# A change to a kernel

A Trainium2 kernel in raw Bass. Each change is traced through the code before it is run; then its result is given, and at the end why.

## The inputs

From the reference program:

~~~python
D_MODEL = 1024
BATCH = 1
SEQ = 256
DEPTH = 1
MEM_LEN = 256
DA_HEADS = 8
DA_DK = D_MODEL // (2 * DA_HEADS)
DA_DV = 2 * DA_DK
Q_BLOCK = 128
RET_HEADS = 4
RET_DV = D_MODEL // RET_HEADS
RET_DK = RET_DV // 2
RET_CHUNK = 128
MEM_HEADS = 4
MEM_DH = D_MODEL // MEM_HEADS
N_BRANCH = 3
BRANCH_W = D_MODEL
N_GROUPS = 4
EXPERTS_PER_GROUP = 4
N_EXPERTS = N_GROUPS * EXPERTS_PER_GROUP
EXPERT_TOPK = 2
D_FF_EXPERT = D_MODEL // 2
DEEPNORM_ALPHA = (2.0 * DEPTH) ** 0.25
DEEPNORM_BETA = (8.0 * DEPTH) ** -0.25
EPS = 1e-5
SPLIT_SIZES = (DA_HEADS * 2 * DA_DK, DA_HEADS * 2 * DA_DK, DA_HEADS * DA_DV,
               RET_HEADS * RET_DK, RET_HEADS * RET_DK, RET_HEADS * RET_DV, RET_HEADS * RET_DV,
               MEM_HEADS * MEM_DH, N_BRANCH * D_MODEL)
SPLIT_POINTS = tuple(int(v) for v in np.cumsum(SPLIT_SIZES)[:-1])
IN_WIDTH = int(sum(SPLIT_SIZES))
VALUE_SLOTS = (2, 5)
_first_inputs = first_inputs
_narrow_inputs = first_inputs
DEPTH_2 = 2
BLOCK = 128
def setup_inputs(seed=0):
    out = dict(first_inputs(seed))
    for name, value in second_inputs(seed + 1).items():
        if name != "x":
            out[name + "_2"] = value
    return out
def setup_inputs(seed=0):
    import zlib
    import numpy as np
    out = dict(_drawn_inputs(seed))
    spreads = {}
    factors = {}
    for name, (base, spread) in spreads.items():
        noise = np.random.default_rng([zlib.crc32(name.encode()), seed]).standard_normal(out[name].shape)
        drawn = base * np.exp(spread * noise) if base else spread * noise
        out[name] = __import__('jax').numpy.asarray(drawn.astype(out[name].dtype))
    for name, factor in factors.items():
        out[name] = (out[name] * factor).astype(out[name].dtype)
    return out
~~~

## The kernel

This version passes the check below. Parts that the changes do not touch are left out, as marked.

~~~python
from contextlib import ExitStack
from dataclasses import dataclass
from typing import Any
import numpy as np
import concourse.bass as bass
from concourse import mybir
F32 = mybir.dt.float32
F32R = mybir.dt.float32r
I32 = mybir.dt.int32
U32 = mybir.dt.uint32
ALU = mybir.AluOpType
ACT = mybir.ActivationFunctionType
AX = mybir.AxisListType
P = 128
D = 1024
KT = D // P
T = 256
TB = T // P
PANEL = 512
SLOT = KT * PANEL
# ... lines 21 to 24 left out
BANKS = 8
# ... lines 26 to 34 left out
assert FF1 == PANEL
# ... lines 36 to 53 left out
def shape_constants():
# ... lines 55 to 73 left out
    for g, w in enumerate(POOL_W):
        r = w // 2
        lo, hi = np.maximum(t - r, 0), np.minimum(t + r + 1, T)
        m = ((t[:, None] >= lo[None]) & (t[:, None] < hi[None])) / (hi - lo)[None] - np.eye(T)
# ... lines 78 to 81 left out
SPLIT = ("da_k", "da_v", "gate1", "m_k", "m_v", "branch1", "gate2", "branch2", "w_o")
TURNED = ("da_v", "m_v")
SPLIT_OF = {"da_k": "x", "da_v": "x", "gate1": "x_late", "gate2": "x_late", "m_k": "mem", "m_v": "mem",
            "branch1": "yret", "branch2": "ymem", "w_o": "merged"}
# ... lines 86 to 88 left out
    for before, n in zip(jobs, jobs[1:]):
        if steps[n][1] not in SPLIT:
            continue
        where = before
        while steps[where - 1][0] in ("ret_score", "mem_score") and steps[before][1] not in TURNED:
            where -= 1
        at.setdefault(where, []).append(("stage",) + steps[n][1:])
    out = []
    for n, q in enumerate(steps):
        out += at.get(n, []) + [q]
    return out
def norm_steps(a, last=()):
    turns = [("ln_turn", a, i) for i in range(4)]
    return turns[:2] + list(last) + turns[2:], [("ln_back", a, i) for i in range(4)]
def mixer1_steps():
    def gemms(name, *jobs):
        return [("gemm", name, i) for i in jobs]
    def splits(name, *parts):
        return [("split", name, i) for i in parts]
# ... lines 108 to 114 stand in the diff
        if h:
            s += [("da_norm", h - 1, 0)]
        s += [fill.pop(0), ("da_turn", h, 0)] + ada(2 + h) + [("da_out", h, 0)]
    s += [("ret_score", 0, 0), ("da_norm", DA_H - 1, 0)]
# ... lines 119 to 137 stand in the diff
    return with_stages(s + [("turn_tok", 0, 0), ("turn_tok", 0, 1), ("rank", 0, 0), ("turn_tok", 0, 2),
                            ("turn_tok", 0, 3)])
def mixer2_steps():
    turns, back = norm_steps(1)
    s = turns + back
    s += [("gemm", "ev_q", i) for i in range(2)]
    s += [("ev_k", 0, 0), ("ev_v", 0, 0), ("gqa_score", 0, 0), ("gqa_score", 1, 0)]
    fill = [("gemm", "ev_p", 0), ("gemm", "ev_p", 1)] + [(n, i, 0) for n in ("pool", "pool_map") for i in range(2)]
    for h in range(GQA_H):
        s += fill[:1] + [("gqa_turn", h, 0)]
        del fill[:1]
        if h + 2 < GQA_H:
            s += [("gqa_score", h + 2, 0)]
        s += [("gqa_out", h, 0)]
    s += [("gemm", "ev_o", i) for i in range(3)]
    turns, back = norm_steps(2, [("gemm", "ev_o", 3)])
    return s + turns + back
def mixer3_steps():
# ... lines 156 to 171 left out
M_LOGIT, M_E, M_A, M_AT, M_OSQ, M_RSTD, M_RSQ, M_GATE, M_MERGED, M_ADA = (
# ... lines 173 to 178 left out
class Lane:
# ... lines 180 to 185 left out
    r0: int
# ... lines 187 to 201 left out
    y_hi_set: Any
    y_copied: Any
    added: Any
def build(nc, w, out):
    ctx = ExitStack()
    def sem(name):
        return ctx.enter_context(nc.semaphore(name))
    with nc.sbuf_tensor("ring_split", [P, FF_SLOTS * SLOT], F32R) as ring_split:
        pass
    ring = ctx.enter_context(nc.sbuf_tensor("ring", [P, FF_SLOTS * SLOT], F32))
    with nc.sbuf_tensor("arena_split", [P, ARENA], F32R) as arena_split:
        pass
    arena = ctx.enter_context(nc.sbuf_tensor("arena", [P, ARENA], F32))
    counts_i = ctx.enter_context(nc.sbuf_tensor("counts_i", [P, N1], I32))
    from_row = ctx.enter_context(nc.sbuf_tensor("from_row", [P, 1], U32))
    psum = ctx.enter_context(nc.psum_tensor("psum", [P, BANKS, 512], F32))
    with nc.sbuf_tensor("mixer_tiles", [P, OVER], F32) as over_mixers:
        pass
    with nc.sbuf_tensor("mixer_split", [P, OVER], F32R) as over_split:
        pass
    stage_hi = ctx.enter_context(nc.sbuf_tensor("stage_hi", [P, STAGES, 1024], F32R))
    stage_lo = ctx.enter_context(nc.sbuf_tensor("stage_lo", [P, STAGES, 1024], F32R))
# ... lines 224 to 227 left out
    with nc.sbuf_tensor("y_split", [P, TB, D], F32R) as y_split:
# ... lines 229 to 247 left out
    def bank(b, *shape):
        v = psum[:, b, :]
        return v.rearrange("p (a b) -> p a b", b=shape[1]) if shape else v
# ... lines 251 to 285 left out
    ymem, yret = memT, rg
    gate, merged = scratch(M_GATE, KT, T), scratch(M_MERGED, KT, T)
# ... lines 288 to 301 left out
    split_tiles = {"x": (xT, gate_hi, merged_lo), "x_late": (xT, late_hi, in_x), "mem": (memT, yda_hi, in_mem),
                   "yret": (yret, yda_hi, in_yret), "ymem": (ymem, yda_hi, in_mem), "merged": (merged, in_yret, merged_lo)}
# ... lines 304 to 307 left out
    s_tile, h_tile = region(R_Q, TB, PANEL), region(R_Q + 1024, TB, PANEL)
# ... lines 309 to 364 left out
    y_hi_set, y_copied, added = sem("y_hi_set"), sem("y_copied"), sem("added")
# ... lines 366 to 386 left out
    FFN_P = [min(PANEL, FFN - c) for c in range(0, FFN, PANEL)]
    feeds = [dict(pairs=[FF1] * E1, n=G1, routed=True, gain=None, weights=E1),
             dict(pairs=FFN_P, n=1, routed=False, gain=(0, 5), weights=0),
             dict(pairs=[PANEL] * (FF2 // PANEL), n=N2, routed=True, gain=(1, 5), weights=1)]
    chunks_before = pairs_before = routed_before = units_before = filled_before = 0
    for f in feeds:
# ... lines 393 to 398 left out
        f["c0"], f["p0"], f["r0"], f["u0"] = chunks_before, pairs_before, routed_before, units_before
# ... lines 400 to 404 left out
        f["ln"] = 2 * feeds.index(f)
# ... lines 406 to 410 left out
    for n, plan in enumerate(plans):
        for s in plan:
            if s[0] in ("ada", "stage", "split", "lam"):
# ... lines 414 to 426 left out
    for name, cols in (("da_q", 1024), ("da_k", 1024), ("da_v", 1024), ("r_q", 512), ("r_k", 512), ("r_v", 1024),
                       ("r_g", 1024), ("m_q", 1024), ("gate0", 1024), ("gate1", 1024), ("gate2", 1024)):
        gemm_src[name] = (w["w_in"][0], at)
        at += cols
    gemm_src["m_k"], gemm_src["m_v"] = (w["w_mem_kv"][0], 0), (w["w_mem_kv"][0], D)
# ... lines 432 to 438 left out
    token_major = ("da_v", "r_v", "m_v", "ev_p", "od_v")
    staged, split_at, last_use = {}, {}, {}
    chunk_use = []
    for q in plans[0]:
        if q[0] == "stage":
            staged[("gemm",) + q[1:]] = len(chunk_use)
            turned = q[1] in TURNED
            early = sum(1 for use in chunk_use if use[0] is w_used)
# ... lines 447 to 461 left out
    def staged_hi(q, n):
        wt = mixer_w_hi[n % HIS]
        return wt.rearrange("p a b -> p (a b)").rearrange("p (a b) -> p a b", b=PANEL) if q[1] in TURNED else wt
# ... lines 465 to 467 left out
    def cols(src, c0, n=PANEL):
# ... lines 469 to 478 left out
    def plan_loads(n, count, start=0):
        at = start
        for s in plans[n]:
            key, words = s, SLOT
            if s[0] == "gemm" and s[2] % 2 == 0:
                src, c0 = gemm_src[s[1]]
                src, free = cols(src, c0 + s[2] // 2 * PANEL), (job_done, done[("gemm", s[1], s[2] + 1)])
# ... lines 486 to 488 left out
            elif s[0] == "ada":
# ... lines 490 to 498 left out
    for n in range(3):
        plan_loads(n, SLOTS)
        f = feeds[n]
        f["main"] = Lane(0, f["at"], f["c0"], f["p0"], f["u0"], f["x0"], f["r0"], f["r0"], job_done,
                         slot_full, fills[:FF_SLOTS], chunk_hi, chunk_lo, x_hi_set, x_lo_set, silu_set, h_set,
                         h_hi_set, h_lo_set, mine_set, perm_set, spread_set, y_hi_set, y_copied, added)
        if f["routed"]:
            f["spare"] = Lane(P, 0, 0, 0, 0, 0, 0, 0, sem(f"spare_job{n}"), [sem(f"spare_full{n}_{k}") for k in range(FF_SLOTS)],
# ... lines 507 to 527 left out
    def layer_norm_scalar(act, settle, n, full, dst, then):
# ... lines 529 to 534 left out
        for half in range(2):
            b = full(("ln_turn", n, 2 * half))
            act.activation(normed[:, 0, half * PANEL:(half + 1) * PANEL], bank(b), ACT.Identity,
# ... lines 538 to 557 left out
    def ln_statistics(dve, settle, n, i, b):
        half, t = i // 2, i % 2
        settle(dve.bn_stats(bn_s[:, t, 6 * half:6 * half + 6], bank(b)))
        if half:
            dve.bn_aggr(bn_a[:, t, :], bn_s[:, t, 0:12]).then_inc(ln_stats, 1)
    def ln_rows(dve, n, full):
        dve.wait_ge(ln_stats, 2 * n + 2)
        dve.wait_ge(ln_root, n + 1)
        dve.scalar_tensor_tensor(ln_shift.unsqueeze(2), bn_a[:, :, 0:1], -1.0, bn_a[:, :, 1:2], ALU.mult,
                                 ALU.mult).then_inc(ln_shifted, 1)
        for half in range(2):
            b = full(("ln_turn", n, 2 * half + 1))
            dve.tensor_scalar(normed[:, 1, half * PANEL:(half + 1) * PANEL], bank(b), bn_a[:, 1, 0:1], bn_a[:, 1, 1:2],
                              ALU.subtract, ALU.mult).then_inc(bank_free[b], 1)
    def ln_result(dve, n, full, before, then):
        for i in range(4):
            before(i)
            b = full(("ln_back", n, i))
            dve.wait_ge(ln_out, KT * n + 2 * i + 2)
            for k in range(2 * i, 2 * i + 2):
                ins = dve.tensor_scalar(acc[:, k, :], bank(b, 2, T)[:, k % 2, :], gain_acc[:, k:k + 1],
                                        bias_acc[:, k:k + 1], ALU.mult, ALU.add)
            ins.then_inc(bank_free[b], 1)
            then(i)
        for i in range(4):
# ... lines 583 to 600 stand in the diff
        at = p % 2 if f["routed"] else t
        return slice(at * P, (at + 1) * P)
    def chunk_view(tensor, f, side, p, c):
        n = f["count"][("chunk", side, p, c)] % STAGES
        rows, width = (2, f["pairs"][p]) if side != "D" else (1, D)
        return tensor[:, n, 0:rows * width].rearrange("p (a b) -> p a b", b=width)
    def chunk_source(f, side, p, c):
        k = panel_order(f).index((side, p)) % FF_SLOTS
        rows, width = (2, f["pairs"][p]) if side != "D" else (1, D)
        words = KT * f["pairs"][p]
        return slot(k, words // width, words)[:, rows * c:rows * (c + 1), :]
    def h_point(f):
        make, split = {}, {}
        order, count, last = f["order"], f["count"], len(f["pairs"]) - 1
        for p in range(last + 1):
            make[order[count[("chunk", "U", p, 3)] + STAGES - 1]] = p
            before_turn = count[("chunk", "G", p + 1, 3 if f["routed"] else 0) if p < last
                                else ("chunk", "D", p - 1, 3)]
# ... lines 619 to 630 left out
    def _(sp):
# ... lines 632 to 641 left out
        def load(s, words, src, wait, full=slot_full):
# ... lines 643 to 645 left out
        def source(f, n, u, side, p):
# ... lines 647 to 649 left out
            elif n == 1:
                gate_w, up_w, down_w = w["ffn_w_gate_2"][0], w["ffn_w_up_2"][0], w["ffn_w_down_2"][0]
                c0 = p * PANEL
            else:
                gate_w, up_w, down_w = w["moe_w_gate_2"][0][u], w["moe_w_up_2"][0][u], w["moe_w_down_2"][0][u]
                c0 = p * PANEL
# ... lines 656 to 659 left out
        def unit_loads(f, n, lane, u):
            for k, (side, p) in enumerate(panel_order(f)):
                if u == 0 and k < FF_SLOTS and lane is f["main"]:
# ... lines 663 to 674 left out
        for n, f in enumerate(feeds):
            for k, one in enumerate(loads[n]):
                if n == 0 and k == SLOTS:
                    small_loads()
                if one is not first_panel:
                    load(*one)
            for u in range(f["n"]):
                unit_loads(f, n, f["main"], u)
            if f["routed"]:
                sp.wait_ge(*bank_through(("rank", n // 2, 0)))
                busiest = sp.value_load(counts_i[0:1, 0:1], min_val=0, max_val=T)
                with sp.If(busiest > P):
                    for u in range(f["n"]):
                        unit_loads(f, n, f["spare"], u)
                    sp.wait_ge(f["spare"].added, 4 * f["n"])
        for i in range(4):
            half, t = i // 2, i % 2
            sp.wait_ge(out_staged, i + 1)
            c = slice(half * PANEL, (half + 1) * PANEL)
# ... lines 694 to 707 left out
    def _(act):
# ... lines 709 to 720 left out
        def copy(out_, s, view, scale=1.0):
            b = full(s)
            act.activation(out_, view(b), ACT.Copy, scale=scale).then_inc(bank_free[b], 1)
        as_blocks = lambda b: bank(b, 2, T)
        def walk(plan):
            for s in plan:
                kind, a, i = s
                if kind == "stage":
                    for n, c in staged_chunks(s):
                        at, fill = panel[("gemm", a, i - i % 2)]
                        if c == 0:
                            act.wait_ge(slot_full[at], 16 * fill)
                        if s == ("stage", "gate1", 0):
# ... lines 734 to 736 left out
                        act.activation(staged_hi(s, n), staged_source(s, c, False), ACT.Copy).then_inc(w_hi_set, 1)
                    continue
                if kind == "split":
                    from_, hi, _ = split_tiles[a]
# ... lines 741 to 745 left out
                    elif a == "mem":
                        act.wait_ge(mem_in, 16)
                        act.wait_ge(*last_use["branch0"])
                    elif a == "yret":
                        act.wait_ge(ret_y, i + 1)
                        act.wait_ge(*last_use["mem"])
                    elif a == "ymem":
                        evacuated(("mem_out", i, 0))
                        act.wait_ge(*last_use["yret"])
                    else:
                        act.wait_ge(merged_set, i + 1)
                        act.wait_ge(*last_use["yret"])
                        act.wait_ge(*last_use["x_late"])
                    act.activation(hi[:, 2 * i:2 * i + 2, :], from_[:, 2 * i:2 * i + 2, :], ACT.Copy)\
                       .then_inc(in_hi_set, 1)
                    if s == ("split", "merged", 0):
                        act.dma_start(xT.rearrange("p k t -> p (k t)"), w["x"][0]).then_inc(x_again, 16)
                    continue
                if kind == "lam":
# ... lines 765 to 769 left out
                elif kind == "gemm" and a in ("da_v", "r_v", "m_v"):
                    dst = {"da_v": dav, "r_v": rv, "m_v": mv}[a]
                    copy(dst[:, i % 2, i // 2 * PANEL:(i // 2 + 1) * PANEL], s, bank)
                elif kind == "gemm" and a in ("da_q", "da_k", "m_q", "m_k", "r_q", "r_k"):
                    dst = {"da_q": daq, "da_k": dak, "m_q": mq, "m_k": mk, "r_q": rq, "r_k": rk}[a]
# ... lines 775 to 803 left out
                elif kind == "da_out":
# ... lines 805 to 807 left out
                    act.activation(osq, psum[:, b, 0:T], ACT.Square).then_inc(da_squared, 1)
                elif kind == "da_norm":
# ... lines 810 to 812 left out
                    act.activation(rstd, psum[:, b, 0:T], ACT.Sqrt, bias=eps, scale=1.0 / P).then_inc(bank_free[b], 1)
# ... lines 814 to 817 left out
                elif kind == "ret_mean":
                    act.wait_ge(ret_centred, a + 1)
                    act.activation(ret_sq, ret_o, ACT.Square).then_inc(ret_squared, 1)
                elif kind == "ret_var":
                    b = full(s)
                    act.activation(ret_stat, psum[:, b, 0:T], ACT.Sqrt, bias=eps, scale=1.0 / 256)\
# ... lines 824 to 841 left out
                elif kind == "mem_out":
                    copy(ymem[:, 2 * a:2 * a + 2, :], s, as_blocks)
                elif kind == "turn_tok":
                    copy(tok[:, i // 2, i % 2 * PANEL:(i % 2 + 1) * PANEL], s, bank)
# ... lines 846 to 861 left out
                elif kind == "ev_k":
                    b = full(s)
                    for g in range(GQA_KV):
                        for half in range(2):
                            ins = act.activation(k2[64 * half:64 * half + 64, g, :], psum[64 * g:64 * g + 64, b, 0:T],
                                                 ACT.Copy)
                    ins.then_inc(bank_free[b], 1)
                elif kind == "ev_v":
                    copy(v2, s, lambda b: psum[:, b, 0:T].rearrange("p (t c) -> p t c", c=P))
# ... lines 871 to 888 left out
                elif kind == "gqa_out":
                    p0 = 64 * (a % 2)
                    copy(mix[p0:p0 + 64, 4 + a // 2, :], s, lambda b: psum[p0:p0 + 64, b, 0:T])
                elif kind == "turn_ws":
                    copy(ws_t[:, 4 * a:4 * a + 4, :], s, lambda b: bank(b, 4, P))
                elif kind == "gemm" and a in ("od_u", "od_v"):
# ... lines 895 to 900 left out
                    else:
                        act.activation(v_tok[:, i % 2, i // 2 * PANEL:(i // 2 + 1) * PANEL], bank(b),
# ... lines 903 to 906 left out
                elif s == ("ln_turn", a, 3):
                    f = feeds[1]
                    if a == 2:
                        act.wait_ge(job_done, done[("gemm", "ev_o", 3)])
                        for q in f["order"][:EARLY]:
                            split_chunk(f, f["main"], q, 0)
                    def round_rows(i):
                        act.wait_ge(ln_out, a * KT + 2 * i + 2)
                        act.activation(x_hi[:, 2 * i:2 * i + 2, :], hT[:, 2 * i:2 * i + 2, :],
                                       ACT.Copy).then_inc(x_hi_set, 1)
# ... lines 917 to 920 left out
        def mixer_loads():
            act.wait_ge(slot_full[0], 16)
            act.dma_start(region(A_PHASE, C_PHASE), w["consts"][:, C_COMMON:C_COMMON + C_PHASE]).then_inc(phase_in, 16)
            act.dma_start(memT.rearrange("p k t -> p (k t)"), w["mem"][0]).then_inc(mem_in, 16)
# ... lines 925 to 939 left out
        def split_chunk(f, lane, q, u):
# ... lines 941 to 945 left out
                act.wait_ge(lane.full[k % FF_SLOTS],
                            16 * (lane.full0[k % FF_SLOTS] + u * len(pairs) + k // FF_SLOTS + 1))
            if n >= STAGES:
                act.wait_ge(lane.job, jobs_of(u) + f["pos"][u][f["order"][n - STAGES]])
            elif u:
                act.wait_ge(lane.job, jobs_of(u - 1) + f["pos"][u - 1][f["order"][n - STAGES]])
            act.activation(chunk_view(stage_hi, f, side, p, c), chunk_source(f, side, p, c), ACT.Copy)\
               .then_inc(lane.chunk_hi, 1)
        def unit(f, lane):
            pairs, count, width = f["pairs"], f["count"], P if f["routed"] else T
            nt, jobs_of = width // P, lambda u: unit_jobs(f, lane, u)
            make, split = h_point(f)
            def take_tokens(u, name):
                for i in range(f["x_parts"]):
                    n = KT // f["x_parts"]
                    act.wait_ge(lane.job, jobs_of(u) + f["pos"][u][(name, 2 * i + 1)])
                    src = bank(2 + i, 4, P)
                    act.activation(x_hi[:, n * i:n * i + n, 0:width], src, ACT.Copy).then_inc(lane.x_hi_set, 1)
# ... lines 964 to 976 stand in the diff
                    if count[q] == STAGES - 1 and u:
                        copy_output(u)
                    if f["routed"] or count[q] >= EARLY:
                        split_chunk(f, lane, q, u)
                    if f["routed"] and count[q] == 2 and u == 0:
                        take_tokens(u, "gather_first")
                    if q in make:
                        p = make[q]
                        act.wait_ge(lane.job, jobs + pos[("chunk", "U", p, 3)])
                        if p == 0 and u == 0 and lane is f["main"]:
                            act.wait_ge(acc_scaled, f["ln"] + 1)
                        if p0 + p:
                            act.wait_ge(lane.h_set, p0 + p)
                        g0 = 4 + p % 2 if nt == 1 else 4 if p else 0
                        act.activation(s_tile[:, 0:nt, 0:pairs[p]], psum[:, g0:g0 + nt, 0:pairs[p]], ACT.Silu)\
                           .then_inc(lane.silu_set, 1)
                    if q in split:
                        p = split[q]
                        act.wait_ge(lane.job, jobs + pos[("turn", p)])
                        t0, blocks = (6 if nt == 2 else 7), pairs[p] // P
                        for t in range(nt):
                            ins = act.activation(h_hi[:, 0:blocks, h_columns(f, p, t)],
                                                 bank(t0 + t, 4, P)[:, 0:blocks, :], ACT.Copy)
                        ins.then_inc(lane.h_hi_set, 1)
                if u < f["n"] - 1:
                    take_tokens(u, "gather")
            def tail():
                copy_output(f["n"])
            return body, tail
# ... lines 1006 to 1023 left out
    def _(dve):
# ... lines 1025 to 1034 left out
        def sum_modulation(n):
            layer, p = n // 12, n % 12
            at, fill = panel[("ada", 0, n)]
            dve.wait_ge(slot_full[at], 16 * fill)
# ... lines 1039 to 1053 left out
        def top_weights(told):
            dve.tensor_tensor(ratio, peak_2, peak_1, ALU.subtract).then_inc(route_diff, 1)
# ... lines 1056 to 1059 left out
        def clear_routes():
            settle(dve.memset(region(R_TAIL + 320, 96), 0.0))
            settle(dve.tensor_copy(counts_i[:, :], region(R_TAIL + 320, N1)))
            settle(dve.tensor_scalar(desc, iota[:, 0:N1], -1.0, float(N1), ALU.mult, ALU.add))
        def choose_units(m, b, s):
            n = (N1, N2)[m]
            logits = psum[:, b, 0:TB * (G1 + N1 if m == 0 else N2)].rearrange("p (t e) -> p t e", t=TB)
            if m == 0:
# ... lines 1068 to 1072 left out
                dve.tensor_tensor(ex_g, group, along(peak_1, G1), ALU.subtract).then_inc(route_diff, 1)
# ... lines 1074 to 1113 left out
        def add_to_result(i, gain, settled):
            if gain is None:
# ... lines 1116 to 1123 left out
        def walk(plan):
            for s in plan:
                kind, a, i = s
                if kind == "stage":
                    for n, c in staged_chunks(s):
                        dve.wait_ge(w_hi_set, n + 1)
                        dve.tensor_tensor(staged_source(s, c, True), staged_source(s, c, False),
                                          staged_hi(s, n).bitcast(F32), ALU.subtract).then_inc(w_lo_set, 1)
                elif kind == "split":
                    from_, hi, lo = (v[:, 2 * i:2 * i + 2, :] for v in split_tiles[a])
                    dve.wait_ge(in_hi_set, split_at[(a, i)])
                    dve.tensor_tensor(lo, from_, hi.bitcast(F32), ALU.subtract).then_inc(in_lo_set, 1)
                elif kind == "lam":
# ... lines 1137 to 1141 left out
                    settle(dve.tensor_tensor(neg_lam, lam_exp[:, 1:2], lam_exp[:, 0:1], ALU.subtract))
# ... lines 1143 to 1167 left out
                elif kind == "da_norm":
# ... lines 1169 to 1171 left out
                    dve.scalar_tensor_tensor(yda[:, a, :], psum[:, bo, 0:T], da_gain, rstd, ALU.mult,
# ... lines 1173 to 1178 left out
                elif kind == "ret_mean":
                    b = full(s)
                    dve.tensor_scalar(ret_stat, psum[:, b, 0:T], 1.0 / 256, None, ALU.mult).then_inc(bank_free[b], 1)
                    evacuated(s)
                    evacuated(("ret_out", a, 0))
                    dve.tensor_tensor(ret_o, ret_o, over(ret_stat, 2), ALU.subtract).then_inc(ret_centred, 1)
                elif kind == "ret_var":
# ... lines 1186 to 1189 left out
                    for k in range(1):
                        evacuated(("gemm", "r_g", a))
                        dve.tensor_tensor(yret[:, 2 * a:2 * a + 2, :], ret_o, rg[:, 2 * a:2 * a + 2, :],
# ... lines 1193 to 1201 left out
                elif kind == "gemm" and a.startswith("branch"):
# ... lines 1203 to 1205 left out
                    mg = merged[:, 2 * i:2 * i + 2, :]
# ... lines 1207 to 1224 left out
                elif kind == "ada":
# ... lines 1226 to 1259 left out
                elif s == ("gemm", "od_v", 3):
# ... lines 1261 to 1272 left out
                    for t in range(TB):
                        settle(dve.tensor_scalar(v_tok[:, t, :], v_tok[:, t, :], bn_a[:, t, 0:1], bn_a[:, t, 1:2],
                                                 ALU.subtract, ALU.mult))
# ... lines 1276 to 1295 left out
                elif kind == "rank":
                    b = full(s)
                    n = (G1, N2)[a]
                    settle(dve.tensor_copy(table[:, 0:2, 0:n], psum[:, b, 0:2 * n].rearrange("p (t e) -> p t e", e=n)))
                    settle(dve.tensor_reduce(peak[:, 0:1], psum[:, b, 2 * n:3 * n], AX.X, ALU.max))
                    dve.tensor_copy(counts_i[:, 0:1], peak[:, 0:1]).then_inc(bank_free[b], 1)
# ... lines 1302 to 1314 left out
        def write_output():
            dve.wait_ge(ln_stats, 12)
            dve.wait_ge(rows_loaded, 2 * 16)
            pieces = [(t, slice(half * PANEL, (half + 1) * PANEL), full(("ln_turn", 5, 2 * half + t)))
                      for half in range(2) for t in range(TB)]
            for t, c, b in pieces:
                dve.scalar_tensor_tensor(out_tok[:, t, c], bank(b), bn_a[:, t, 0:1], out_rows[:, 0, c], ALU.subtract,
# ... lines 1322 to 1327 left out
        def lows(f, lane, q, u):
            _, side, p, c = q
            dve.wait_ge(lane.chunk_hi, lane.c0 + u * f["chunks"] + (f["count"][q] + 1))
            dve.tensor_tensor(chunk_view(stage_lo, f, side, p, c), chunk_source(f, side, p, c),
                              chunk_view(stage_hi, f, side, p, c).bitcast(F32), ALU.subtract).then_inc(lane.chunk_lo, 1)
        def early_low(i):
            if i < EARLY:
                lows(feeds[1], feeds[1]["main"], feeds[1]["order"][i], 0)
        def rest_of_rows(i):
            dve.wait_ge(x_hi_set, feeds[1]["x0"] + i + 1)
            dve.tensor_tensor(x_lo[:, 2 * i:2 * i + 2, :], hT[:, 2 * i:2 * i + 2, :],
                              x_hi[:, 2 * i:2 * i + 2, :].bitcast(F32), ALU.subtract).then_inc(x_lo_set, 1)
        def own_places(f, lane, u):
            dve.tensor_copy(mine.unsqueeze(2), table[:, :, u:u + 1]).then_inc(lane.mine_set, 1)
            dve.wait_ge(lane.mine_set, 2 * (lane.t0 + u) + 1)
            for t in range(TB):
                ins = dve.tensor_scalar(perm[:, t, 0:P], iota[:, lane.cap0:lane.cap0 + P], mine[:, t:t + 1],
                                        mine[:, TB + t:TB + t + 1], ALU.is_equal, ALU.mult)
            ins.then_inc(lane.perm_set, 1)
        def own_weights(f, lane, u):
            k = f["weights"]
            dve.tensor_copy(mine_w[:, :, 0:k], weights[:, :, u * k:(u + 1) * k]).then_inc(lane.mine_set, 1)
        def unit(f, lane):
            pairs, count, width = f["pairs"], f["count"], P if f["routed"] else T
            nt = width // P
            make, split = h_point(f)
            def take_tokens(fill, parts):
                for i in parts:
                    n = KT // f["x_parts"]
                    dve.wait_ge(lane.x_hi_set, fill + (i + 1))
                    src = bank(2 + i, 4, P)
                    dve.tensor_tensor(x_lo[:, n * i:n * i + n, 0:width], src,
# ... lines 1360 to 1368 stand in the diff
                    add_to_result(i, f["gain"], lane.added)
            def body(u):
                pos = f["pos"][u]
                jobs, p0 = unit_jobs(f, lane, u), lane.p0 + u * len(pairs)
                fill = lane.x0 + f["x_parts"] * u
                for q in f["order"]:
                    n = count[q]
                    if f["routed"] and u and n == STAGES - 1:
                        split_output(u)
                    if f["routed"] or n >= EARLY:
                        lows(f, lane, q, u)
                    if f["routed"] and n < f["x_parts"] and u == 0:
                        take_tokens(fill, (n,))
                    if f["routed"] and u < f["n"] - 1 and lane is f["main"] and n == after_index(f):
                        dve.wait_ge(lane.job, jobs + pos[("index",)])
                        dve.tensor_copy(from_row[:, 0:1], bank(2)[:, 0:1]).then_inc(index_set, 1)
                    if n == STAGES + 3:
                        if u:
# ... lines 1387 to 1392 left out
                    if q in make:
# ... lines 1394 to 1397 left out
                        elif f["routed"]:
                            dve.wait_ge(lane.spread_set, lane.r0 + u + 1)
                        for t in range(nt):
                            s_t, u_t, h_t = (s_tile[:, t, 0:pairs[p]], psum[:, 6 + t, 0:pairs[p]],
                                             h_tile[:, t, 0:pairs[p]])
                            if f["routed"]:
                                e = p if f["weights"] > 1 else 0
                                ins = dve.scalar_tensor_tensor(h_t, s_t, own_w[:, t, e:e + 1], u_t, ALU.mult,
                                                               ALU.mult)
                            else:
                                ins = dve.tensor_tensor(h_t, s_t, u_t, ALU.mult)
                        ins.then_inc(lane.h_set, 1)
                        if p == 0 and f["routed"] and u < f["n"] - 1:
                            dve.wait_ge(lane.perm_set, lane.t0 + u + 1)
                            own_places(f, lane, u + 1)
                            own_weights(f, lane, u + 1)
                    if q in split:
                        p = split[q]
                        dve.wait_ge(lane.h_hi_set, p0 + (p + 1))
                        t0, blocks = (6 if nt == 2 else 7), pairs[p] // P
                        for t in range(nt):
                            part = h_columns(f, p, t)
                            ins = dve.tensor_tensor(h_lo[:, 0:blocks, part], bank(t0 + t, 4, P)[:, 0:blocks, :],
                                                    h_hi[:, 0:blocks, part].bitcast(F32), ALU.subtract)
# ... lines 1422 to 1431 stand in the diff
            return body, tail
        def joined(f):
            dve.wait_ge(added, 4 * (f["u0"] + f["n"]))
            own_places(f, f["spare"], 0)
            own_weights(f, f["spare"], 0)
        for n in range(3):
            f = feeds[n]
            walk(plans[n])
            if f["routed"]:
                evacuated(("rank", n // 2, 0))
                own_places(f, f["main"], 0)
                if n == 0:
                    weigh_experts(0)
                own_weights(f, f["main"], 0)
            passes(dve, n, f, unit, joined)
            dve.wait_ge(added, 4 * (f["u0"] + f["n"]))
        walk(plans[3])
    @block.tensor
    def _(pe):
# ... lines 1451 to 1457 left out
        def turn4(s, pairs):
            b = open_bank(s)
            for n, (src, col) in enumerate(pairs):
                ins = pe.transpose(psum[0:src.shape[1], b, col:col + src.shape[0]], src,
                                   ident[0:src.shape[0], 0:src.shape[0]])
            ins.then_inc(job_done, 1)
        def split_product(s):
            _, a, i = s
            _, x_hi, x_lo = split_tiles[SPLIT_OF[a]]
            if a in TURNED:
                nxt = ("gemm", a, i + 1)
                banks = [open_bank(s), open_bank(nxt)]
                for n, c in staged_chunks(s):
                    pe.wait_ge(w_lo_set, n + 1)
                    hi, lo = staged_hi(s, n), staged_source(s, c, True)
                    for t in range(TB):
                        tokens = slice(t * P, (t + 1) * P)
                        for k in range(2):
                            if i == 0 and t == 0:
                                pe.wait_ge(in_lo_set, split_at[(SPLIT_OF[a], c)])
                            for m, (wt, xt) in enumerate(((hi, x_hi), (lo, x_hi), (hi, x_lo))):
# ... lines 1479 to 1486 left out
            for m, (n, c) in enumerate(staged_chunks(s)):
                pe.wait_ge(w_lo_set, n + 1)
                hi, lo = staged_hi(s, n), staged_source(s, c, True)
                for k in range(KT):
                    if i == 0 and m == 0 and k % 2 == 0:
                        pe.wait_ge(in_lo_set, split_at[(SPLIT_OF[a], k // 2)])
                    for j, (wt, xt) in enumerate(((hi, x_hi), (hi, x_lo), (lo, x_hi))):
# ... lines 1494 to 1498 left out
        def walk(plan):
            for s in plan:
# ... lines 1501 to 1557 left out
                elif kind == "da_out":
                    evacuated(("da_turn", a, 0))
                    if a == 0:
                        for n in range(4):
                            evacuated(("gemm", "da_v", n))
                    b = open_bank(s)
                    for k in range(TB):
                        ins = pe.matmul(psum[:, b, 0:T], dav[:, k, a * P:(a + 1) * P], a_turn[:, k, :], start=(k == 0),
                                        stop=(k == TB - 1))
                    ins.then_inc(job_done, 1)
                elif kind == "da_norm":
                    pe.wait_ge(da_squared, a + 1)
                    b = open_bank(s)
                    pe.matmul(psum[:, b, 0:T], ones, osq, start=True, stop=True).then_inc(job_done, 1)
# ... lines 1572 to 1590 left out
                elif kind in ("ret_mean", "ret_var"):
                    if kind == "ret_mean":
# ... lines 1593 to 1595 left out
                    src = ret_o if kind == "ret_mean" else ret_sq
                    b = open_bank(s)
                    for k in range(2):
                        ins = pe.matmul(psum[:, b, 0:T], ones, src[:, k, :], start=(k == 0), stop=(k == 1))
                    ins.then_inc(job_done, 1)
                elif kind == "mem_score":
                    if a == 0:
                        for n in ("m_q", "m_k"):
# ... lines 1604 to 1614 left out
                elif kind == "mem_out":
                    evacuated(("mem_turn", a, 0))
                    if a == 0:
                        for n in range(4):
                            evacuated(("gemm", "m_v", n))
# ... lines 1620 to 1626 left out
                elif kind == "ln_turn":
                    half, t = i // 2, i % 2
                    src = z if a == 0 else acc
                    if a in (0, 2, 4):
                        for k in range(2):
                            evacuated(("gemm", ("w_o", "ev_o", "od_o")[a // 2], 2 * half + k))
                    else:
                        f = feeds[a // 2]
                        parts = max(2 * half + 2, min(job_bank(s), 3) + 1)
                        pe.wait_ge(added, 4 * (f["u0"] + f["n"] - 1) + parts)
                    turn4(s, [(src[:, 4 * half + k, t * P:(t + 1) * P], k * P) for k in range(4)])
# ... lines 1638 to 1642 left out
                elif kind == "logits":
# ... lines 1644 to 1647 left out
                    for t in range(TB):
                        for k in range(KT):
                            if t == 0:
                                pe.wait_ge(ln_out, 4 * a * KT + k + 1)
                            ins = pe.matmul(psum[:, b, t * n:(t + 1) * n], hT[:, k, t * P:(t + 1) * P],
# ... lines 1653 to 1657 left out
                elif kind == "rank":
# ... lines 1659 to 1662 left out
                    for c, terms in enumerate((((ustrict, 0),), ((ustrict, 1), (ones, 0)), ((ones, 0), (ones, 1)))):
                        for k, (lhs, t) in enumerate(terms):
                            ins = pe.matmul(psum[:, b, c * n:(c + 1) * n], lhs, mask[t], start=(k == 0),
                                            stop=(k == len(terms) - 1))
                    ins.then_inc(job_done, 1)
                elif kind in ("ev_k", "ev_v"):
                    at, fill = panel[("ev_k", 0, 0)]
                    pe.wait_ge(slot_full[at], 16 * fill)
                    wt = slot(at, KT, KT * 256)
                    b = open_bank(s)
                    if kind == "ev_k":
                        for k in range(KT):
                            ins = pe.matmul(psum[:, b, 0:T], wt[:, k, 0:P], hT[:, k, :], start=(k == 0),
                                            stop=(k == KT - 1))
                    else:
                        for t in range(TB):
                            for k in range(KT):
                                ins = pe.matmul(psum[:, b, t * P:(t + 1) * P], hT[:, k, t * P:(t + 1) * P],
# ... lines 1681 to 1713 left out
                elif kind == "gqa_out":
# ... lines 1715 to 1719 left out
                    for k in range(TB):
                        ins = pe.matmul(psum[p0:p0 + 64, b, 0:T], v2[:, k, c0:c0 + 64], at2[:, k, :],
# ... lines 1722 to 1738 left out
        def unit(f, lane):
            pairs, count, width = f["pairs"], f["count"], P if f["routed"] else T
            nt = width // P
            def products(dsts, lhs, rhs, first, last):
                (lhs_hi, lhs_lo), terms = lhs, []
                for n, (dst, (rhs_hi, rhs_lo)) in enumerate(zip(dsts, rhs)):
                    terms += [(dst, lhs_hi, rhs_hi, first, False), (dst, lhs_hi, rhs_lo, False, False)]
                for dst, (rhs_hi, _) in zip(dsts, rhs):
                    terms.append((dst, lhs_lo, rhs_hi, False, last))
                for dst, a, b, start, stop in terms:
                    ins = pe.matmul(dst, a, b, start=start, stop=stop)
                return ins
            def gather(number):
                pe.wait_ge(lane.perm_set, number)
                for i in range(4):
                    for k in range(2):
                        for t in range(TB):
                            c = (2 * i + k) * P
                            ins = pe.matmul(gather_bank(i)[:, k, :], tok[:, t, c:c + P],
# ... lines 1758 to 1765 stand in the diff
                            if f["routed"]:
                                ins = pe.matmul(bank(i, 2, T)[:, k, :], y_split[:, c, at:at + P], spread,
                                                start=(c == 0), stop=(c == 1))
                            else:
                                ins = pe.transpose(bank(i, 2, T)[:, k, c * P:(c + 1) * P], y_tok[:, c, at:at + P],
                                                   ident)
                    ins.then_inc(lane.job, 1)
            def take_rows(number):
                pe.wait_ge(rows_in, 16 * number)
                for i in range(4):
                    for k in range(2):
                        c = (2 * i + k) * P
                        ins = pe.transpose(gather_bank(i)[:, k, :], x_rows[:, c:c + P], ident)
                    ins.then_inc(lane.job, 1)
            def number_tokens(number):
                pe.wait_ge(lane.perm_set, number)
                for t in range(TB):
                    ins = pe.matmul(bank(2)[:, 0:1], perm[:, t, 0:P], token_no[:, t:t + 1], start=(t == 0),
# ... lines 1784 to 1793 left out
            def body(u):
                first = u == 0
                p0, table, fill = lane.p0 + u * len(pairs), lane.t0 + u + 1, lane.x0 + f["x_parts"] * u
                if f["routed"] and first:
                    gather(table)
                if not first:
                    pe.wait_ge(lane.x_lo_set, fill + f["x_parts"])
                for q in f["steps"][u]:
                    if q[0] == "chunk":
# ... lines 1803 to 1819 left out
                        if first and side == "G" and p == 0:
                            pe.wait_ge(lane.x_lo_set, fill + c * f["x_parts"] // 4 + 1)
                        pe.wait_ge(lane.chunk_lo, lane.c0 + u * f["chunks"] + n + 1)
                        hi, lo = chunk_view(stage_hi, f, side, p, c), chunk_view(stage_lo, f, side, p, c)
                        if side == "D":
                            for t in range(nt):
                                part = h_columns(f, p, t)
                                ins = products([psum[:, 2 * t + m, :] for m in range(2)],
                                               (h_hi[:, c, part], h_lo[:, c, part]),
                                               [(hi[:, 0, m * PANEL:(m + 1) * PANEL],
                                                 lo[:, 0, m * PANEL:(m + 1) * PANEL]) for m in range(2)],
                                               p == 0 and c == 0, p == len(pairs) - 1 and c == pairs[p] // P - 1)
                        else:
                            b0 = 6 if side == "U" else 4 + p % 2 if width == P else 4 if p else 0
                            for k in range(2):
                                for t in range(nt):
                                    part = slice(t * P, (t + 1) * P)
                                    ins = products([psum[:, b0 + t, 0:pairs[p]]],
                                                   (x_hi[:, 2 * c + k, part], x_lo[:, 2 * c + k, part]),
                                                   [(hi[:, k, :], lo[:, k, :])], c == 0 and k == 0,
                                                   c == 3 and k == 1)
                        ins.then_inc(lane.job, 1)
                    elif q[0] == "turn":
                        p = q[1]
                        pe.wait_ge(lane.h_set, p0 + (p + 1))
                        if p == 0 and f["routed"]:
                            pe.wait_ge(lane.spread_set, lane.r0 + u + 1)
# ... lines 1847 to 1857 left out
                    elif q == ("gather", 0):
                        if lane is f["main"]:
# ... lines 1860 to 1862 left out
            def tail():
                scatter(lane.u0 + f["n"])
            return body, tail
# ... lines 1866 to 1897 left out
def column_panels(a):
    lead, w = a.shape[:-2], a.shape[-1]
    b = a.reshape(*lead, KT, P, w)
    parts = [np.moveaxis(b[..., c:c + PANEL], -2, -3).reshape(*lead, P, -1) for c in range(0, w, PANEL)]
    return np.concatenate([np.ascontiguousarray(x).reshape(*lead, -1) for x in parts], axis=-1)
def row_panels(a):
    lead, h = a.shape[:-2], a.shape[-2]
    parts = [np.moveaxis(a[..., r:r + PANEL, :].reshape(*lead, -1, P, D), -2, -3).reshape(*lead, -1)
             for r in range(0, h, PANEL)]
# ... lines 1907 to 1910 left out
def kernel(**inputs):
# ... lines 1912 to 1915 left out
    for name, value in {**inputs, "columns": columns_of(inputs), "routers": routers_of(inputs),
                        "consts": shape_constants()}.items():
        a = np.ascontiguousarray(column_panels(np.asarray(value)) if name in COLUMN_PANELS else
                                 row_panels(np.asarray(value)) if name in ROW_PANELS else
                                 turned_panels(np.asarray(value)) if name == "ada_w_2" else
                                 turned_rows(np.asarray(value)) if name in ("x", "mem") else value)
# ... lines 1922 to 1928 left out
~~~

## The check

Each version is built for the chip and then run in the instruction-level simulator with its race detector on. The run must end, and the outputs must be finite and agree with the reference within bounds. A version can fail by a data race, a semaphore race, a deadlock, NaN or inf, wrong values, a read of memory that it has not written, or a refusal by the build. The simulator fills memory that was never written with NaN and refuses most reads of bytes that still belong to an earlier tile. The race detector takes semaphore waits and drains, with what follows from them, as order. Queue order serves between TensorE's matmuls and transposes, except in the row-tile case below; on another engine it does not order a compute instruction's write after an earlier compute instruction's read, whatever the distance. It also counts as data races, when nothing orders them, two engines on one PSUM bank and 32-partition quadrant, reads included; two matmuls from different row tiles of one tiling mode into one bank and quadrant; and two Pool instructions in which different Q7 cores both read or both write the same 16 partitions, the cores being counted from each operand's start partition. A wait on an engine's compute instruction covers its earlier compute instructions. Most reads of SBUF or PSUM bytes last written under another tensor's name are refused, padding included.

## Change 1, to the kernel above

~~~diff
--- before.py
+++ after.py
@@ -108,7 +108,7 @@
     def ada(*panels):
         return [("ada", 0, n) for n in panels]
     s = gemms("da_q", 0) + splits("x", 0, 1, 2, 3) + gemms("da_q", 1, 2, 3) + gemms("da_k", 0, 1, 2, 3)
-    s += gemms("da_v", 0, 1, 2, 3) + [("lam", 0, 0)] + ada(0, 1)
+    s += ada(0) + gemms("da_v", 0, 1) + [("lam", 0, 0)] + ada(1) + gemms("da_v", 2, 3)
     fill = [q for name, n in (("r_q", 2), ("r_k", 2), ("r_v", 4), ("r_g", 4), ("gate0", 4)) for q in gemms(name, *range(n))]
     for h in range(DA_H):
         s += [("da_score", h, 0), ("da_score", h, 1), fill.pop(0)]
@@ -119,19 +119,19 @@
     fill = gemms("m_q", 0, 1, 2, 3) + gemms("branch0", 0, 1, 2, 3)
     for h in range(RET_H):
         s += [("ret_out", h, 0)] + (splits("x_late", 0, 1, 2, 3) if h == RET_H - 1 else [])
-        s += [fill.pop(0)] + ada(10 + h) + [("ret_mean", h, 0)]
+        s += [fill.pop(0)] + (ada(10 + 2 * h, 11 + 2 * h) if h < 2 else ada(12 + h)) + [("ret_mean", h, 0)]
         s += ([("ret_score", h + 1, 0)] if h + 1 < RET_H else []) + [fill.pop(0), ("ret_var", h, 0)]
-    s += gemms("gate1", 0, 1) + splits("mem", 0, 1, 2, 3) + gemms("gate1", 2, 3) + ada(14)
-    s += gemms("m_k", 0, 1) + ada(15) + gemms("m_k", 2, 3) + ada(16)
-    s += gemms("m_v", 0, 1) + ada(17) + gemms("m_v", 2, 3) + splits("yret", 0, 1, 2, 3) + ada(18)
+    s += gemms("gate1", 0, 1) + splits("mem", 0, 1, 2, 3) + ada(16) + gemms("gate1", 2, 3) + ada(17)
+    s += gemms("m_k", 0, 1) + ada(18) + gemms("m_k", 2, 3) + ada(19)
+    s += gemms("m_v", 0, 1) + ada(20) + gemms("m_v", 2, 3) + splits("yret", 0, 1, 2, 3)
     s += [("mem_score", 0, 0)] + gemms("branch1", 0)
     for h in range(1, MEM_H):
         s += [("mem_score", h, 0)] + gemms("gate2", h - 1) + [("mem_turn", h - 1, 0)] + gemms("branch1", h)
-        s += [("mem_out", h - 1, 0)] + ada(18 + h)
+        s += [("mem_out", h - 1, 0)] + ada(20 + h)
     s += splits("ymem", 0, 1, 2) + [("mem_turn", MEM_H - 1, 0)] + gemms("gate2", 3) + [("mem_out", MEM_H - 1, 0)]
     s += splits("ymem", 3)
     for i in range(4):
-        s += gemms("branch2", i) + splits("merged", i) + (ada(22 + i) if i < 2 else [])
+        s += gemms("branch2", i) + splits("merged", i)
     s += [("gemm", "w_o", i) for i in range(3)]
     turns, back = norm_steps(0, [("gemm", "w_o", 3)])
     s += turns + back + [("logits", 0, 0)]
@@ -583,18 +583,24 @@
             dve.wait_ge(*bank_through(("ln_back", n, i)))
         dve.sem_inc(acc_scaled, 1)
     def passes(eng, n, f, unit_of, joined):
-        run(f, *unit_of(f, f["main"]))
+        body, tail = unit_of(f, f["main"])
+        for u in range(f["n"] - 1):
+            body(u)
+        busiest = eng.value_load(counts_i[0:1, 0:1], min_val=0, max_val=T) if f["routed"] else None
+        body(f["n"] - 1)
         if not f["routed"]:
+            tail()
             return
-        busiest = eng.value_load(counts_i[0:1, 0:1], min_val=0, max_val=T)
         with eng.If(busiest > P):
+            tail()
             joined(f)
-            run(f, *unit_of(f, f["spare"]))
+            spare_body, spare_tail = unit_of(f, f["spare"])
+            for u in range(f["n"]):
+                spare_body(u)
+            spare_tail()
             eng.wait_ge(f["spare"].added, 4 * f["n"])
-    def run(f, body, tail):
-        for u in range(f["n"]):
-            body(u)
-        tail()
+        with eng.Else():
+            tail()
     def unit_jobs(f, lane, u):
         return lane.jobs_at + f["ends"][u]
     def h_columns(f, p, t):
@@ -964,13 +970,14 @@
             def copy_output(u):
                 act.wait_ge(lane.job, jobs_of(u))
                 if f["routed"]:
-                    act.activation(y_split[:, 0, :].rearrange("p (a b) -> p a b", a=2), psum[:, 0:2, :],
-                                   ACT.Copy).then_inc(lane.y_hi_set, 1)
+                    for half in range(2):
+                        act.activation(y_split[:, 0, half * PANEL:(half + 1) * PANEL], bank(half),
+                                       ACT.Copy).then_inc(lane.y_hi_set, 1)
                     return
                 for t in range(nt):
                     ins = act.activation(y_tok[:, t, :].rearrange("p (a b) -> p a b", a=2),
                                          psum[:, 2 * t:2 * t + 2, :], ACT.Copy)
-                ins.then_inc(lane.y_copied, 1)
+                ins.then_inc(lane.y_copied, 2)
             def body(u):
                 pos, jobs, p0 = f["pos"][u], jobs_of(u), lane.p0 + u * len(pairs)
                 for q in f["order"]:
@@ -1360,9 +1367,10 @@
                                       x_hi[:, n * i:n * i + n, 0:width].bitcast(F32), ALU.subtract)\
                        .then_inc(lane.x_lo_set, 1)
             def split_output(u):
-                dve.wait_ge(lane.y_hi_set, lane.r0 + u)
-                hi, lo = (y_split[:, n, :].rearrange("p (a b) -> p a b", a=2) for n in range(2))
-                dve.tensor_tensor(lo, psum[:, 0:2, :], hi.bitcast(F32), ALU.subtract).then_inc(lane.y_copied, 1)
+                for half in range(2):
+                    dve.wait_ge(lane.y_hi_set, 2 * (lane.r0 + u - 1) + half + 1)
+                    hi, lo = (y_split[:, n, half * PANEL:(half + 1) * PANEL] for n in range(2))
+                    dve.tensor_tensor(lo, bank(half), hi.bitcast(F32), ALU.subtract).then_inc(lane.y_copied, 1)
             def add_output(value):
                 for i in range(4):
                     dve.wait_ge(lane.job, value + (i + 1))
@@ -1422,10 +1430,10 @@
                         ins.then_inc(lane.h_lo_set, 1)
                 if u < f["n"] - 1:
                     take_tokens(fill + f["x_parts"], range(f["x_parts"]))
-            def tail():
-                if lane is f["main"] and f["ln"] < 4:
+                elif lane is f["main"] and f["ln"] < 4:
                     dve.wait_ge(modp1_set, 1)
                     ln_fold(dve, settle, f["ln"] + 1)
+            def tail():
                 if f["routed"]:
                     split_output(f["n"])
                 add_output(unit_jobs(f, lane, f["n"]))
@@ -1758,8 +1766,8 @@
                                             perm[:, t, 0:P], start=(t == 0), stop=(t == TB - 1))
                     ins.then_inc(lane.job, 1)
             def scatter(value):
-                pe.wait_ge(lane.y_copied, value)
                 for i in range(4):
+                    pe.wait_ge(lane.y_copied, 2 * value - (1 if f["routed"] and i < 2 else 0))
                     for k in range(2):
                         at = (2 * i + k) * P
                         for c in range(2):
~~~

### Trace

1. The diff, hunk by hunk.
 - `mixer1_steps`: ada panels move among the gemms (24 panels, slots, banks, `lam` position).
 - `passes`: `run` goes, `value_load` of `counts_i` moves before the last `body`, and `tail` is emitted in both `If` and `Else`.
 - ACT `copy_output`: the routed copy is split into banks 0 and 1, with `y_hi_set` +1 each. The unrouted `y_copied` becomes +2.
 - DVE `split_output`: two halves, each waiting on `y_hi_set` and giving `y_copied` +1.
 - DVE `body`/`tail`: `ln_fold` moves from `tail` to the end of the last `body`.
 - PE `scatter`: the `y_copied` wait moves into the loop over `i`, and routed `i < 2` waits for one less.

2. Is every ada panel still issued once, in order? Old: 0, 1, then `2 + h` for the heads, 10..13, 14..18, `18 + h` for h=1..3 (19..21), then 22 and 23. New: 0, 1, the same 2..9, then h=0 gives 10, 11; h=1 gives 12, 13; h=2, 3 give `12 + h` = 14, 15. Then 16, 17, 18, 19, 20, and `20 + h` = 21..23. That is 24 panels, each once and ascending. Loads, banks and `done` are derived from the plan by `plan_loads` and its neighbours. The slot-recycling details for ada and the `with_stages` job list are partly left out, so nothing more is claimed about them.

3. Does `lam` before `("gemm","da_v",2)` lose a producer? The DVE `lam` branch computes `neg_lam` from `lam_exp`. It now sits after ada 0 and da_v 0, 1. The printed lines give it no data from da_v or ada 1. The remaining lines are left out; no fault follows from what is printed.

4. Does the earlier `value_load(counts_i...)` still follow its writer? The writer is `dve.tensor_copy(counts_i[:, 0:1], peak[:, 0:1]).then_inc(bank_free[b], 1)` in the rank step. DVE itself runs `evacuated(("rank", n // 2, 0))` before `passes`. On PE, the first body's `gather` does `pe.wait_ge(lane.perm_set, number)`, and `perm_set` is incremented by DVE after that copy. ACT in its first body waits in `take_tokens(u, "gather_first")` for `lane.job` from that gather. For a routed feed at least one body (n-1 of them, with G1 = 4 for feed 0) runs before the load, so the value is written and ordered.

5. Do the two branches balance? With busiest > P: `tail`, `joined`, all spare bodies, `spare_tail`, the wait. Otherwise only `tail`. The main lane's counts are the same in either branch. The SP engine takes its own decision from the same `counts_i`. DVE's `joined` waits `added >= 4 * (f["u0"] + f["n"])` after `tail`, which supplies it through `add_output`. The exact API of `eng.Else()` is not printed.

6. `ln_fold` in the last body: for feed 1, n=1, u=0, so `u < f["n"] - 1` is false and the `elif` runs once. For routed feed 0, it runs at u=3. Its place in DVE order remains after the last loop trip and before `split_output(f["n"])`; only the load comes between. `lane is f["main"]` keeps it from running in the spare.

7. `y_hi_set` numbers. Feed 0 has r0=0. u=1: DVE waits 2*(0+0)+0+1 = 1 and then 2. ACT gave 1 after bank 0 and 2 after bank 1. u=2: 3 and 4. Tail u=4: 7 and 8. A feed with r0=4 starts at 9, after 8 increments. The counts agree.

8. `y_copied` numbers. A routed unit adds 1+1; the unrouted one adds 2 in a single increment. After 4 routed units: 8. Feed 1 then reaches 10, and its scatter with value 5 waits for 10 because `f["routed"]` is false. For a routed value of 4: `i` = 0, 1 wait for 7, and `i` = 2, 3 wait for 8. These are consistent too.

9. Does the 7 cover the columns read? `at = (2 * i + k) * P`: i=0 reads 0..255 and i=1 reads 256..511, all in half 0 (0..511) of `y_split` for both c=0 (hi) and c=1 (lo). So the SBUF inputs are complete at 2*value-1.

10. Does the 7 also cover the destination? The scatter writes `bank(i, 2, T)[:, k, :]`, so i=0 writes PSUM bank 0 and i=1 writes PSUM bank 1. The y sums sit in banks 0 and 1: with nt=1 the "D" products go to `psum[:, 2 * t + m, :]` for m=0, 1. Half 1 of the split reads bank 1: `dve.tensor_tensor(lo, bank(half), ...)` with half=1. Its increment is the eighth. PE at i=1 needs only 7, which half 0 gives. So the matmul into bank 1 may start while DVE's subtraction is still reading bank 1, or has not begun.

11. Could another wait order them? In a middle unit the scatter is one of `f["steps"][u]`. DVE issues `split_output(u)` before `lows` of chunk STAGES-1, so a `chunk_lo` wait on that chunk would cover both halves if the scatter comes later; its place is in left-out lines. The tail has no such chunk: PE's `tail` is `scatter(lane.u0 + f["n"])` alone, right after the last body. Every `chunk_lo` it waited on precedes DVE's `split_output(f["n"])`. Between i=0 and i=1 there is only the same wait, for 7. Nothing waits for the eighth increment until i=2.

12. Could ACT cover it? ACT's bank 1 copy gives `y_hi_set`, which PE does not wait on here. DVE's first half needs only value 7 of `y_hi_set`, so the ACT read of bank 1 is not behind `y_copied` = 7 either. Previously one wait on `y_copied` stood behind a single subtraction reading `psum[:, 0:2, :]`, which released both banks. That release of bank 1 is gone.

13. The Trainium skill's PSUM page says a TensorE write and a VectorE or ScalarE access on the same bank and quadrant at once raise a collision, and that such accesses need a semaphore by bank. The tail of feed 0's main lane meets this on any schedule, as an unordered pair: PE writing bank 1 against DVE (and ACT) reading bank 1.

14. Weighing: counts, panels and load moves hold as far as printed. Bank 1 in the routed tail scatter has no order. The overwritten sums could also give wrong values, but the unordered access comes first. A data race is forecast.

Verdict before the run: it fails with a data race (chance of passing: 4 in 100).

### Result

The version failed with a data race.

~~~text
PsumBankConflict: PSUM bank conflict (core 0): PE WRITE(psum) and the earlier Activation READ(psum) both use PSUM bank 1, partitions 0-31, and nothing orders them: the earlier instruction is Activation instruction #340 and engine PE is only synchronized with Activation instructions through #339.
Prior Instruction I-1925 : ACT Activation out=[dt.float32r@y_split_set+512:[[2048, 128], [1, 512]]] in=[dt.float32@psum_set+512:[[4096, 128], [1, 512]], 0, 1, 0] func=ActivationFunctionType.Copy  update:S[y_hi_set]++1
Current Instruction I-16522 :  PE Matmult wait:S[y_copied]>=1 out=[dt.float32@psum_set+512:[[4096, 128], [1, 256]]] in=[dt.float32r@arena_split_set+10752:[[15744, 128], [1, 256]], dt.float32r@y_split_set+256:[[2048, 128], [1, 128]]] start_tensor_calc=True stop_tensor_calc=False tile_size=(128, 128) tile_position=(0, 0) 
~~~

## Trying a fix

Steps 10 to 12 found this: the Matmult's `y_copied`>=1 is `2 * value - 1` with value 1, its +512 output is `i` = 1, bank 1, and Activation #340 is the second-half copy. It shows in a middle unit, before step 13's tail. `i` = 1 needs `2 * value`.

~~~diff
--- before.py
+++ after.py
@@ -1768,5 +1768,5 @@
             def scatter(value):
                 for i in range(4):
-                    pe.wait_ge(lane.y_copied, 2 * value - (1 if f["routed"] and i < 2 else 0))
+                    pe.wait_ge(lane.y_copied, 2 * value - (1 if f["routed"] and i == 0 else 0))
                     for k in range(2):
                         at = (2 * i + k) * P
~~~

At `i` = 1 the count `2 * value` comes from the second subtraction, which itself waits for ACT's bank 1 copy, so both reads precede the matmul. At `i` = 0 the lower count covers bank 0 and columns 0 to 255. No total changes, and neither the second subtraction nor ACT's bank 1 copy waits for the `i` = 1 matmuls, so no new deadlock follows. The run stopped at an early scatter, so the `Else` branch, the moved `value_load` and the later feeds remain untested; that risk is modest. Chance of passing: 88 in 100.

The patched version passed the check.

The pass confirms that the full `y_copied` count at `i` = 1 orders bank 1; the patched version was not run on a chip. The patch cures the fault. It gives up the overlap of the `i` = 1 matmuls with the second subtraction, and keeps the early start at `i` = 0. The printed lines show no second place to mend. The other hunks passed together, so none is proven alone. In a run each routed feed takes only one side of `eng.If(busiest > P)`, and the printed lines do not show which, so the pass need not have tried both.

## Why change 1 failed

The rule is the check's, and the message applies it: two engines that use one PSUM bank in the same 32-partition quadrant must be ordered, reads included, whatever columns they address. The Trainium skill's PSUM page agrees. Before the change, one wait for a subtraction over both banks supplied that order.

By that page an overlap on a chip raises an error and spoils data; an early `start` matmul would also overwrite sums not yet copied.

The trace in hindsight. Steps 10 and 12 decided it, and both hold.

Step 6 has one false clause, "only the load comes between": `passes` now loads before the last `body`, so the load precedes `ln_fold`, and in a routed feed what stands between `ln_fold` and `split_output(f["n"])` is the `eng.If` branch. The forecast does not rest on it.

Steps 13 and 14 placed the fault in the tail. That pair is unordered too, but the first scatter met it earlier. The result settles step 11's doubt for that scatter: no `chunk_lo` wait had covered it. DVE's read there was unordered as well, though the message names ACT: the second subtraction waits for ACT's bank 1 copy, so a wait behind it would have ordered ACT too. The patched version orders both reads.

Steps 2, 3 and 11 rested partly on left-out lines; step 4's G1 = 4 is not printed in the kernel. The try's placing of value 1 in a middle unit rests on left-out lines too, since the call of `scatter` in `body` is not printed.

To carry over. When one completion wait is split into partial waits per piece, check each piece's wait against the PSUM bank its matmul overwrites, including the other engines' reads there, as well as against the operand columns it reads.
